# A change to a kernel

A Trainium2 kernel in raw Bass. Each change is traced through the code before it is run; then its result is given, and at the end why.

## The inputs

From the reference program:

~~~python
D_MODEL = 2048
BATCH = 1
SEQ = 256
DEPTH = 2
CTX_LEN = 256
GRID_W = 64
N_EVEN = (DEPTH + 1) // 2
N_ODD = DEPTH // 2
ADA_CHUNKS = 6
NORM_EPS = 1e-6
A_WIDTH = D_MODEL // 2
A_HEAD_DIM = 64
A_HEADS = A_WIDTH // (2 * A_HEAD_DIM)
ROPE_BASE = 10000.0
Q_BLOCK = 128
B_WIDTH = D_MODEL - A_WIDTH
B_HEAD_DIM = 64
B_HEADS = B_WIDTH // B_HEAD_DIM
DECAY_LORA = 64
ICLR_LORA = 64
GATE_LORA = 160
GN_EPS = 64e-5
B_COLS = 3 * B_WIDTH + 2 * DECAY_LORA + 2 * ICLR_LORA + GATE_LORA
IN_COLS = 3 * A_WIDTH + B_COLS
CONV_WIDTH = 31
CONV_CH = D_MODEL
D_FF = 4 * D_MODEL
kernel_name = 'hybrid_diffattn_rwkv7_conformer_dit'
~~~

The reference program's inputs, by name, type and shape:

~~~text
x: float32 [1, 256, 2048]
c: float32 [1, 2048]
ctx: float32 [1, 256, 2048]
c_ctx: float32 [2048]
ada_w: float32 [2, 2048, 12288]
ada_b: float32 [2, 12288]
norm1_g: float32 [2, 2048]
norm2_g: float32 [2, 2048]
mlp_w1: float32 [2, 2048, 8192]
mlp_w2: float32 [2, 8192, 2048]
mix_in_w: float32 [1, 2048, 6560]
mix_out_w: float32 [1, 2048, 2048]
q_norm_g: float32 [1, 64]
k_norm_g: float32 [1, 64]
lambda_q1: float32 [1, 64]
lambda_k1: float32 [1, 64]
lambda_q2: float32 [1, 64]
lambda_k2: float32 [1, 64]
subln_g: float32 [1, 128]
shift_mu: float32 [1, 3488]
decay_w0: float32 [1, 2, 1024]
decay_up: float32 [1, 2, 64, 1024]
iclr_a0: float32 [1, 2, 1024]
iclr_up: float32 [1, 2, 64, 1024]
gate_up: float32 [1, 160, 1024]
k_k: float32 [1, 1024]
k_a: float32 [1, 1024]
r_k: float32 [1, 16, 64]
gn_w: float32 [1, 1024]
gn_b: float32 [1, 1024]
conv_pw1_w: float32 [1, 2048, 4096]
conv_pw1_b: float32 [1, 4096]
conv_dw_w: float32 [1, 31, 2048]
conv_dw_b: float32 [1, 2048]
conv_ln_g: float32 [1, 2048]
conv_ln_b: float32 [1, 2048]
conv_pw2_w: float32 [1, 2048, 2048]
conv_pw2_b: float32 [1, 2048]
~~~

## The kernel

This version passes the check below. Parts that the changes do not touch are left out, as marked.

~~~python
from contextlib import ExitStack
import itertools
import numpy as np
import concourse.bass as bass
from concourse import mybir
ALU = mybir.AluOpType
ACT = mybir.ActivationFunctionType
F32 = mybir.dt.float32
F32R = mybir.dt.float32r
AX_X = mybir.AxisListType.X
P = 128
D = 2048
KT = D // P
SEQ = 256
# ... lines 15 to 20 left out
HEADS = 8
# ... lines 22 to 28 left out
TAPS = 31
PADW = TAPS // 2
# ... lines 31 to 34 left out
LEVELS = 6
HB = P // 2
def shape_constants():
# ... lines 38 to 52 left out
    lev = []
# ... lines 54 to 74 left out
class Steps:
# ... lines 76 to 85 left out
    def link(self, ins):
        self.inc(ins)
        self.wait()
# ... lines 89 to 101 left out
C_HR, C_OR, C_OKA = 10, 13, 16
C_N = 17
PE_F = 7
# ... lines 105 to 115 left out
class Pass:
    def __init__(self, reg, off):
        self.reg, self.off = reg, off
    def n(self, per, c=0):
        return self.reg * per + (self.off * per + c)
    def ds(self, n, first=0):
        return bass.ds(self.reg * n + (self.off * n + first), n)
    def next(self):
        return Pass(self.reg, self.off + 1)
    def last(self):
        return Pass(self.reg, self.off - 1)
# ... lines 127 to 138 left out
        sb("bv", P, SEQ)
# ... lines 140 to 144 left out
        sb("th", P, 2, TOK)
# ... lines 146 to 152 left out
        sb("kd", P, 2, TOK)
# ... lines 154 to 197 left out
def build_trunk(nc, a, out):
    with ExitStack() as top:
        def sb(stack, name, shape, dt=F32):
            return stack.enter_context(nc.sbuf_tensor(name, shape, dt))
        def sem(name):
            return top.enter_context(nc.semaphore(name))
# ... lines 204 to 206 left out
        ps = top.enter_context(nc.psum_tensor("ps", [P, 8, NB], F32))
# ... lines 208 to 214 left out
        part = line[:, 2:4, :]
# ... lines 216 to 218 left out
        ident = sb(top, "ident_t", [P, P])
# ... lines 220 to 271 left out
        rw, at = rwkv_memory(nc)
# ... lines 273 to 296 left out
        COLS = P0_ROWS + P1_ROWS + 2 * 96
# ... lines 298 to 304 left out
        norm_std, norm_xn, tr_ps, tr_ts, tr_hi, tr_lo = (sem(n) for n in ("norm_std", "norm_xn", "tr_ps", "tr_ts", "tr_hi", "tr_lo"))
# ... lines 306 to 319 left out
        def send(sp, src, n, before, between=None):
# ... lines 321 to 370 left out
        def pe_product(pe, m, groups, before_chunk=None, bank_free=None):
            for c in range(NCH):
# ... lines 373 to 376 left out
                for g, (stationary, wc, x_hi, x_lo, dst, opens) in enumerate(groups):
                    if c == 0 and bank_free:
                        bank_free(g)
                    for kk in range(CHUNK):
# ... lines 381 to 387 left out
                        for i, (l, r) in enumerate(seq):
                            mm = pe.matmul(dst, l, r, start=(first and i == 0 and opens), stop=(last and i == 2),
                                           skip_group_check=True)
# ... lines 391 to 409 left out
        def pe_joined(pe, m, base, before_chunk=None, bank_free=None):
            for c in range(NCH):
# ... lines 412 to 415 left out
                for j in range(4):
                    if c == 0 and j == 0:
                        bank_free()
                    for kk in range(CHUNK):
                        k = c * CHUNK + kk
                        both = xa[:, k, :, :].rearrange("p a t -> p (a t)")
                        pe.matmul(ps[:, base + j, :], split_hi[:, c, kk, j * P:(j + 1) * P], both, start=(k == 0), stop=False,
                                  skip_group_check=True)
# ... lines 424 to 426 left out
        def pe_transposes(pe, n0, src, tiles):
            per = NB // (tiles * P)
            for i in range(KT // per):
# ... lines 430 to 432 left out
                for j in range(per):
                    for t in range(tiles):
                        k = i * per + j
                        o = (j * tiles + t) * P
                        tr = pe.transpose(ps[:, n % 4, o:o + P], src[:, t, k * P:(k + 1) * P], ident[:, :])
                tr.then_inc(tr_ps, 1)
        def pe_first_turns(pe, k0, k1):
            for k in range(k0, k1):
                if k >= 4:
                    pe.wait_ge(xt_ok, k - 3)
                for t in range(4):
                    tr = pe.transpose(ps[:, k % 4, t * P:(t + 1) * P], xn4[:, t, k * P:(k + 1) * P], ident[:, :])
# ... lines 445 to 449 left out
        def dve_first_columns(dve, steps, p):
            dve.wait_ge(col_ps, 2 * p + 2)
            for st in range(2):
                for o in (4 * p, 16 + 4 * p):
                    ins = nc.vector.tensor_tensor(mcol[:, 32 * st + o:32 * st + o + 4], ps[:, 6, COLS + 32 * st + o:COLS + 32 * st + o + 4],
# ... lines 455 to 467 left out
        def dve_first_modulate(dve, k0, k1):
            for k in range(k0, k1):
# ... lines 470 to 472 left out
                for n, sh in ((0, 32), (1, 0)):
                    ins = nc.vector.tensor_scalar(tmpa[:, k % 2, n * SEQ:(n + 1) * SEQ], xT[:, k, n * SEQ:(n + 1) * SEQ],
# ... lines 475 to 507 left out
        def act_squares(act, steps, k, count, tiles=range(2)):
# ... lines 509 to 524 left out
        def dve_modulate(dve, n0, col, hi, lo, behind_first):
            g, sh = col
            for c in range(NCH):
                for n in (n0 + 2 * c, n0 + 2 * c + 1):
# ... lines 529 to 531 left out
                    for seg in range(2):
                        k = 2 * (n - n0) + seg
                        ins = nc.vector.tensor_scalar(tmpa[:, n % 2, seg * SEQ:(seg + 1) * SEQ], ps[:, n % 4, seg * SEQ:(seg + 1) * SEQ],
# ... lines 535 to 548 left out
        def act_stats(act, q, x, xn, tiles):
            for t in range(tiles):
                ins = nc.scalar.activation(xn[:, t, :], x[:, t, :], ACT.Square, accum_out=small[:, t:t + 1])
# ... lines 552 to 555 left out
        def dve_scale(dve, q, steps, x, xn, tiles):
            dve.wait_ge(norm_std, q + 1)
            steps.link(nc.vector.reciprocal(small[:, 8:8 + tiles], small[:, 4:4 + tiles]))
            for t in range(tiles):
                ins = nc.vector.tensor_scalar(xn[:, t, :], x[:, t, :], small[:, 8 + t:9 + t], None, ALU.mult)
# ... lines 561 to 737 left out
        def lambda_sums(dve, steps):
# ... lines 739 to 743 left out
            steps.link(nc.vector.tensor_scalar(sub, sub, 1.0 - LAM_INIT, None, ALU.mult))
            nc.vector.memset(lam[:, 6:7], 0.0).then_inc(at_rp, 1)
        def lambda_difference(dve, steps):
            dve.wait_ge(at_lam, 1)
            steps.link(nc.vector.tensor_tensor(lam[:, 4:5], lam[:, 3:4], lam[:, 2:3], ALU.subtract))
            steps.link(nc.vector.tensor_scalar(lam[:, 5:6], lam[:, 4:5], -LAM_INIT, None, ALU.add))
        def col_of(name, i=0, n=1):
            if name in P0:
                return pcol[:, 0, P0[name] + i:P0[name] + i + n]
# ... lines 753 to 767 stand in the diff
        FIRST_PREP = dict(norm=2, a=[2, 7], z=[2, 7], cum=[7, 2, 7, 2])
        def prep_bank(x, kind, n=0):
            banks = (FIRST_PREP if x.off == 0 else PREP)[kind]
            return banks if kind == "norm" else banks[n]
        KEYB, VALB, SOLB = [5, 3], [6, 4], [5, 6, 3, 4]
        GB, SB, QB, OB = [7, 2], [5, 6], [3, 4], [0, 1]
        NST = NSTEP - 1
        ST, EN = [0, P], [P, 0]
        def place(d, j):
            return SCAN[d][j // 2], own_half((j + d) % 2)
        def scores_at(j):
            return rw["scl"][:, :, j - 4, :, :] if j >= 4 else rw["scc"][:, :, j, :, :]
        def strict_scores(b):
            return rw["scl" if b else "scc"][:, :, :, 0, :]
        flat = lambda n: rw[n][:, :, :, :].rearrange("p d c s -> p (d c s)")
        lora_in = flat("ep").rearrange("p (j s t) -> p j s t", j=2, s=2)
        gate_rows = flat("en")[:, 0:2 * (SEQ + 2)].rearrange("p (s t) -> p s t", s=2)
# ... lines 785 to 791 stand in the diff
                for j, r0 in ((1, AW), (2, 2 * AW)):
                    pool.dma_start(R[:, j, :, 1:SEQ + 1], rwkv_d[x.ds(P, r0), :].rearrange("p (s t) -> p s t", s=2)).then_inc(rws["in"], 16)
                pool.dma_start(R[:, 0, 1, 1:SEQ + 1], rwkv_d[x.ds(P), SEQ:TOK]).then_inc(rws["in"], 16)
                pool.dma_start(rw["wup"][0:HD, :, :], a["decay_up"][0].rearrange("d r n -> r d n")[:, :, x.ds(P)]).then_inc(rws["in"], 16)
                pool.dma_start(rw["aup"][:, :], a["iclr_up"][0].rearrange("d r n -> (d r) n")[:, x.ds(P)]).then_inc(rws["in"], 16)
                pool.dma_start(rw["wup"][HD:HD + 1, :, :], a["decay_w0"][:, :, x.ds(P)]).then_inc(rws["in"], 16)
            def load_gate_up(x):
                pool.wait_ge(rws["g_ps"], x.n(1, 1))
                steps.inc_now()
                pool.dma_start(rw["gup"][:, 0, :], a["gate_up"][0, 0:P, x.ds(P)]).then_inc(rws["gin"], 16)
                pool.dma_start(rw["gup"][0:32, 1, :], a["gate_up"][0, P:GATE, x.ds(P)]).then_inc(rws["gin"], 16)
# ... lines 803 to 805 left out
            W, G, T = rws, nc.gpsimd, rw["table"]
            pool.wait_ge(W["cst"], 64)
            t12, kd, o = rw["t12"], rw["kd"], rw["o"]
            bonus = t12[:, 1, 0:SEQ]
            two = lambda x: x.rearrange("p (s t) -> p s t", s=2)
            column = lambda x, c: T[:, x.off, c:c + 1]
            def normalised(x):
# ... lines 813 to 815 left out
                pool.wait_ge(W["bv"], x.n(1, 1))
                steps.link(G.tensor_tensor(mixed, mixed, bonus_val[x.off % 2], ALU.add))
            def gated(x):
                pool.wait_ge(W["gc"], x.n(1, 1))
                G.tensor_tensor(yT[:, HEADS + x.off, :], mixed, gate_val, ALU.mult).then_inc(W["y"], 1)
                pool.wait_ge(W["y"], x.n(1, 2))
            def chunk_decays(x):
                pool.wait_ge(W["prod"], x.n(2, 2))
                for c in range(3):
                    for d in range(2):
                        steps.inc(G.tensor_tensor(rw["pm"][:, d, c, 0:1], rw["ep"][:, d, SCAN[d][c], EN[d]:EN[d] + 1],
                                                  rw["en"][:, d, SCAN[d][c + 1], ST[d]:ST[d] + 1], ALU.mult))
            def bonus_rows(x):
                steps.link(G.tensor_tensor(bonus, kd[:, 0, SEQ:TOK], kd[:, 1, SEQ:TOK], ALU.add))
                steps.link(G.tensor_scalar(bonus, bonus, column(x, C_RK), None, ALU.mult))
                G.tensor_tensor(bonus, bonus, rw["r"][:, :], ALU.mult).then_inc(W["pr"], 1)
                pool.wait_ge(W["pr"], x.n(1, 1))
            def shifted(x, n, src, tmp, dst):
                steps.link(G.tensor_tensor(tmp, src[..., 0:SEQ], src[..., 2:SEQ + 2], ALU.add))
                steps.link(G.tensor_scalar(tmp, tmp, column(x, C_HR + n), None, ALU.mult))
                steps.link(G.tensor_scalar(dst, src[..., 1:SEQ + 1], column(x, C_OR + n), None, ALU.mult))
                return G.tensor_tensor(dst, dst, tmp, ALU.add)
            def shifted_rows(x):
                pool.wait_ge(W["in"], x.n(96, 96))
# ... lines 840 to 845 stand in the diff
                x = Pass(0, i)
                chunk_decays(x)
# ... lines 848 to 856 stand in the diff
                if i == HEADS - 2:
                    gate_bias(pool, 0, 2)
                    for g in range(4):
                        gate_part(pool, 0, 0, 2, g)
        def act_lora_loads(act):
            for j, r0 in enumerate((WL0, AL0)):
                act.dma_start(lora_in[:, j, :, 1:SEQ + 1], rwkv_d[r0:r0 + P, :].rearrange("p (s t) -> p s t", s=2)).then_inc(rws["lora"], 16)
            act.dma_start(gate_rows[:, 0, 1:SEQ + 1], rwkv_d[GL0:GL0 + P, SEQ:TOK]).then_inc(rws["lora"], 16)
            act.dma_start(gate_rows[0:32, 1, 1:SEQ + 1], rwkv_d[GL0 + P:GL0 + GATE, SEQ:TOK]).then_inc(rws["lora"], 16)
        def act_lora_squash(act):
            W = rws
            act.wait_ge(W["init"], 1)
            nc.scalar.activation(rw["th"][:, 0, :], rw["t12"][:, 0, :], ACT.Tanh).then_inc(W["cst2"], 1)
            act.wait_ge(W["cst2"], 1)
            act.dma_start(rw["th"][0:HD, 1, :], rw["th"][HD:P, 0, :]).then_inc(W["th"], 16)
# ... lines 872 to 874 left out
        def act_constant_loads(act):
            for n in ("tri", "blk", "smask", "lmask"):
# ... lines 877 to 883 left out
                act.dma_start(dst, src).then_inc(rws["cst"], 16)
        def rwkv_act(act, steps, attention):
            W, T = rws, rw["table"]
            four = lambda b: ps[:, b, :].rearrange("p (t s) -> p t s", t=4)
            def key_squares(x):
                act.wait_ge(W["k"], x.n(1, 1))
                nc.scalar.activation(rw["t12"][:, 0, :], rw["k"][:, :], ACT.Square, scale=T[:, x.off, C_KK:C_KK + 1]).then_inc(W["sq"], 1)
            def rates(x):
                for d in range(2):
                    act.wait_ge(W["a_ps"], x.n(2, d + 3))
                    nc.scalar.activation(rw["a"][:, d, :], ps[:, prep_bank(x, "a", d), :], ACT.Sigmoid,
                                         bias=T[:, x.off, C_A0 + d:C_A0 + d + 1]).then_inc(W["a"], 1)
# ... lines 896 to 902 left out
            def exponentials(x, ns):
                for n in ns:
                    d, pr = n // 2, n % 2
                    act.wait_ge(W["cum_ps"], x.n(4, n + 1))
# ... lines 907 to 910 left out
                    nc.scalar.activation(rw["en"][:, d, 2 * pr:2 * pr + 2, :], src, ACT.Exp, scale=C_DECAY).then_inc(W["cum"], 1)
            def turned(x):
                for n, dst in enumerate([rw["vt"][:, :, :], rw["kht"][:, 0, :, :], rw["bht"][:, 0, :, :],
                                         rw["kht"][:, 1, :, :], rw["bht"][:, 1, :, :]]):
                    act.wait_ge(W["tr_ps"], x.n(5, n + 1))
                    nc.scalar.activation(dst, four(TRB[n]), ACT.Copy, scale=-1.0 if n in (2, 4) else 1.0).then_inc(W["tr"], 1)
# ... lines 917 to 919 left out
            def deviation(x):
                act.wait_ge(W["epi_ps"], x.n(3, 3))
                if x.off < HEADS - 1:
                    act.wait_ge(W["bv"], x.next().n(1, 1))
                nc.scalar.activation(gn_std, ps[:, EPI, SEQ:TOK], ACT.Sqrt, scale=1.0 / HD, bias=epsc[:, 1:2]).then_inc(W["sqo"], 1)
            def gate_values(x):
# ... lines 926 to 936 stand in the diff
                                     ACT.Copy).then_inc(W["so"], 1)
            def value_inputs(x, b):
                act.wait_ge(W["so_ps"], x.n(8, 3 + b))
                nc.scalar.activation(rw["rx"][:, 4 * b:4 * b + 4, :, 0, :], ps[:, VALB[b], :].rearrange("p (j h k) -> p j h k", h=2, k=HD),
                                     ACT.Copy).then_inc(W["so"], 1)
            def solutions(x, p):
                act.wait_ge(W["so_ps"], x.n(8, 5 + p))
                nc.scalar.activation(rw["uw"][:, 2 * p:2 * p + 2, :, :, :].rearrange("p j h q k -> p (j h q k)"), ps[:, SOLB[p], :],
                                     ACT.Copy).then_inc(W["so"], 1)
            def transitions(x):
                act.wait_ge(W["gg_ps"], x.n(4, 4))
                for d in range(2):
                    nc.scalar.activation(rw["gg"][:, d, :, :], ps[:, GB[d], 0:(NST - 1) * HD].rearrange("p (j k) -> p j k", k=HD),
                                         ACT.Copy).then_inc(W["gg"], 1)
            def state(x, j):
                act.wait_ge(W["st_ps"], x.n(NST, j + 1))
                o = slice(j * HD, (j + 1) * HD)
                if j % 2 == 0:
                    nc.scalar.activation(rw["sp"][:, j, :, :], ps[:, SB[0]:SB[1] + 1, o], ACT.Copy).then_inc(W["sp"], 1)
                else:
                    act.wait_ge(W["pr"], x.n(1, 1))
                    for d in range(2):
                        ins = nc.scalar.activation(rw["sp"][:, j, d, :], ps[:, SB[d], o], ACT.Copy, scale=rw["pm"][:, d, j // 2, 0:1])
                    ins.then_inc(W["sp"], 1)
            def inverse(x, first, last):
# ... lines 962 to 965 left out
                if not last:
                    decays(x.next())
                for k in range(NT_DVE):
# ... lines 969 to 975 left out
                    elif k == 2:
                        value_inputs(x, 0)
                    elif k == 3:
                        value_inputs(x, 1)
                    if 4 <= k < 8 and not last:
# ... lines 981 to 988 stand in the diff
                    key_norm(x.next())
            def scan(x, last):
                for p in range(4):
                    solutions(x, p)
                transitions(x)
                for j in range(NST):
                    state(x, j)
                if not last:
                    turned(x.next())
# ... lines 998 to 1040 left out
        def dve_lora(dve, steps, part):
            W, V = rws, nc.vector
            R, T, cur = rw["rkv"], rw["table"], rw["cur"]
            two = lambda x: x.rearrange("p (s t) -> p s t", s=2)
            kd0 = rw["kd"][:, 0, :]
# ... lines 1046 to 1066 left out
        def rwkv_dve(dve, steps, attention):
# ... lines 1068 to 1070 left out
            two = lambda x: x.rearrange("p (s t) -> p s t", s=2)
            kd0 = rw["kd"][:, 0, :]
            t12 = rw["t12"]
            four = lambda x: x.rearrange("p (t s) -> p t s", t=4)
            EX, IN = [0, 1], [1, 0]
            kd1 = rw["kd"][:, 1, :]
# ... lines 1077 to 1102 left out
            def shift_value(x, part):
                if part == 0:
                    steps.wait()
                    shift_sum(two(kd1), R[:, 2, :, :])
                elif part == 1:
                    shift_half(two(kd1), 2)
                else:
                    shift_mix(two(rw["v"][:, :]), R[:, 2, :, :], two(kd1), 2).then_inc(W["v"], 1)
# ... lines 1111 to 1115 left out
                    steps.inc(V.tensor_scalar(rw["kd"][:, :, :], rw["a"][:, :, :], cur[:, C_KA:C_KA + 1], cur[:, C_OKA:C_OKA + 1], ALU.mult, ALU.add))
# ... lines 1117 to 1119 left out
                    steps.inc(V.tensor_tensor(rw["kd"][:, :, :], rw["kd"][:, :, :], kb, ALU.mult))
# ... lines 1121 to 1134 left out
            def scaled_keys(x, d):
                dve.wait_ge(W["cum"], x.n(4, 2 * d + 2))
# ... lines 1137 to 1140 left out
            def scaled_queries(x):
                for d in range(2):
                    ins = V.tensor_tensor(rw["kx"][:, d, 0:2, 0, :], two(rw["kk"][:, 0:SEQ]), rw["ep"][:, d, 0:2, EX[d]:EX[d] + P], ALU.mult)
                    if d == 0:
                        steps.link(ins)
                ins.then_inc(W["prod"], 1)
            def late_queries(x):
                for d in range(2):
# ... lines 1149 to 1152 left out
                    ins = V.tensor_tensor(rw["kx"][:, d, 2:4, 1, :], two(rw["r"][:, :]), ep[:, 2:4, IN[d]:IN[d] + P], ALU.mult)
                    if d == 0:
                        steps.inc(ins)
                ins.then_inc(W["prod"], 1)
            def mask_early(x):
                m = rw["smask"][:, :, 0:2 * HB].rearrange("p (o s) n -> p o s n", o=1).to_broadcast([P, 2, 2, 2 * HB])
                for h in range(2):
                    dve.wait_ge(W["sc_ps"], x.n(NSC, h + 1))
                    V.tensor_tensor(rw["scc"][:, h, :, :, :].rearrange("p (c s) q t -> p c s (q t)", s=2),
                                    ps[:, EARLY_SC[h], :].rearrange("p (c s n) -> p c s n", c=2, s=2), m, ALU.mult).then_inc(W["sc"], 1)
            def mask_late(x, c, h):
                g = 2 * c + h
                dve.wait_ge(W["sc_ps"], x.n(NSC, 2 + g + 1))
                V.tensor_tensor(rw["scl"][:, h, 2 * c:2 * c + 2, :, :].rearrange("p s q t -> p s (q t)"),
                                ps[:, LATE_SC[c][h], :].rearrange("p (s n) -> p s n", s=2), rw["smask"][:, :, :], ALU.mult).then_inc(W["sc"], 1)
            def masked(x, k):
                lev, b = k // 2, k % 2
                m = rw["lmask"][:, lev, :, :].rearrange("p (o s) t -> p o s t", o=1).to_broadcast([P, 4, 2, HB])
                out = rw["mb"][:, b, :, :].rearrange("p (n s) t -> p n s t", s=2)
                if lev == 0:
                    dve.wait_ge(W["sc"], x.n(NSC, 6 if b else 2))
                    steps.link(V.tensor_tensor(out, strict_scores(b).rearrange("p h (c s) t -> p (h c) s t", s=2), m, ALU.mult))
# ... lines 1175 to 1183 stand in the diff
                V.tensor_tensor(rw["tt"][:, b, :, :], ps[:, ZB[b], :].rearrange("p (j s) -> p j s", s=HB), eye, ALU.add).then_inc(W["tt"], 1)
            def centred(x):
                dve.wait_ge(W["epi_ps"], x.n(3, 2))
                dve.wait_ge(W["o"], x.n(4, 4))
                V.scalar_tensor_tensor(out=rw["o"][:, :], in0=ps[:, EPI, 0:SEQ], scalar=-1.0 / HD, in1=rw["o"][:, :],
                                       op0=ALU.mult, op1=ALU.add).then_inc(W["om"], 1)
# ... lines 1190 to 1195 left out
            def affine(x):
                steps.wait()
                steps.inc(V.tensor_scalar(mixed, mixed, T[:, x.off, C_GW:C_GW + 1], T[:, x.off, C_GB:C_GB + 1], ALU.mult, ALU.add))
            def with_bonus(x):
                steps.wait()
                dve.wait_ge(W["bv"], x.n(1, 1))
                steps.inc(V.tensor_tensor(mixed, mixed, bonus_val[x.off % 2], ALU.add))
            def gated(x):
                dve.wait_ge(W["g_ps"], x.n(1, 2))
                V.tensor_tensor(yT[:, HEADS + x.off, :], mixed, ps[:, EPI, 0:SEQ], ALU.mult).then_inc(W["y"], 1)
            def bonus_values(x):
                dve.wait_ge(W["epi_ps"], x.n(3, 1))
                V.tensor_tensor(bonus_val[x.off % 2], ps[:, EPI, 0:SEQ], rw["v"][:, SEQ:TOK], ALU.mult).then_inc(W["bv"], 1)
            def inverse(x, first, last):
                mask_early(x)
                masked(x, 0)
                if not first:
                    centred(x.last())
# ... lines 1214 to 1230 stand in the diff
                for r in range(2):
                    q = rw["kx"][:, :, 2:4, 1, own_half(r)]
                    V.tensor_tensor(q, ps[:, QB[r], 0:4 * HB].rearrange("p (d t s) -> p d t s", d=2, t=2), q, ALU.add).then_inc(W["o"], 1)
            def scan(x, first, last):
                if last:
                    group_scales(x, first)
                    late_corrections(x)
                    return
                n = x.next()
# ... lines 1240 to 1252 left out
            def outputs(x):
# ... lines 1254 to 1259 left out
                for h in range(2):
                    cross = lambda b: b.rearrange("p (t q s) -> p t q s", t=2, q=2)[:, :, 1 - h, :]
                    o = cross(rw["o"][own_half(h), :])
                    V.tensor_tensor(o, o, cross(ps[own_half(h), OB[1 - h], 0:SEQ]), ALU.add).then_inc(W["o"], 1)
# ... lines 1264 to 1308 left out
        def rwkv_pe(pe, attention):
# ... lines 1310 to 1335 left out
            def decay_sums(x, n):
# ... lines 1337 to 1351 left out
                mm.then_inc(W["cum_ps"], 1)
            def turn(x, n):
# ... lines 1354 to 1358 left out
                for t in range(4):
                    tile = R["v"][:, t * P:(t + 1) * P] if n == 0 else src[:, d, t, :]
                    tr = pe.transpose(ps[:, TRB[n], t * P:(t + 1) * P], tile, ident[:, :])
                tr.then_inc(W["tr_ps"], 1)
            def early_scores(x):
                pe.wait_ge(W["prod"], x.n(2, 1))
                pe.wait_ge(W["tr"], x.n(5, 2))
                for j in range(4):
                    for d in range(2):
                        t, q = place(d, j)
                        for h in range(2):
# ... lines 1370 to 1372 left out
                            if (j, d) == (3, 1):
                                mm.then_inc(W["sc_ps"], 1)
            def late_scores(x, c):
                if c == 0:
                    pe.wait_ge(W["prod"], x.n(2, 2))
                    pe.wait_ge(W["tr"], x.n(5, 5))
                else:
                    pe.wait_ge(W["sc"], x.n(NSC, 1))
                for s in range(2):
                    for d in range(2):
                        t, q = place(d, 4 + 2 * c + s)
                        for h in range(2):
# ... lines 1385 to 1388 left out
                            if (s, d) == (1, 1):
                                mm.then_inc(W["sc_ps"], 1)
            def opened(x, b, first, last):
                pe.wait_ge(W["sc"], x.n(NSC, 6 if b else 2))
                if not first:
                    pe.wait_ge(W["o"], x.last().n(4, 4))
                if b and not last:
                    pe.wait_ge(W["a"], x.next().n(2, 2))
# ... lines 1397 to 1423 stand in the diff
            def variance(x):
                pe.wait_ge(W["sqo"], x.n(2, 1))
                pe.matmul(ps[:, EPI, SEQ:TOK], R["blk"][:, :], R["t12"][:, 0, 0:SEQ], start=True, stop=True).then_inc(W["epi_ps"], 1)
            def gates(x):
                pe.wait_ge(W["gin"], x.n(32, 32))
                pe.wait_ge(W["sqo"], x.n(2, 1 if x.off < HEADS - 1 else 2))
# ... lines 1430 to 1436 left out
            def inverse(x, first, last):
                early_scores(x)
                if not last:
                    rates(x.next(), 0)
# ... lines 1441 to 1444 left out
                if not last:
                    rates(x.next(), 1)
                opened(x, 0, first, last)
                update(x, 0)
                if not first:
                    variance(x.last())
                if not last:
                    decays(x.next(), 0)
                opened(x, 1, first, last)
# ... lines 1454 to 1464 stand in the diff
                            gates(x.last())
                    elif k in (2, 3):
                        value_inputs(x, k - 2, last)
                    elif 4 <= k < 8 and not last:
                        decay_sums(x.next(), k - 4)
# ... lines 1470 to 1472 left out
                    elif k == 9 and not last:
                        key_norm(x.next())
                update(x, NS - 2)
                update(x, NS - 1)
            def turned_keys(x, s):
                for c in range(4):
                    for r in range(2):
                        d = (s + r) % 2
                        t, q = place(d, 2 * c + s)
                        mm = pe.matmul(ps[q, KEYB[s], c * P:(c + 1) * P], R["kx"][:, d, t, 0, q], ident[:, :], start=True, stop=True)
                mm.then_inc(W["so_ps"], 1)
            def value_inputs(x, b, last):
                if b and not last:
                    pe.wait_ge(W["lw"], x.next().n(2, 1))
                for j in range(4 * b, 4 * b + 4):
                    for h in range(2):
                        for d in range(2):
                            t, q = place(d, j)
# ... lines 1491 to 1499 stand in the diff
                    for h in range(2):
                        for d in range(2):
                            q = place(d, j)[1]
                            o = (2 * (j % 2) + h) * P
                            mm = pe.matmul(ps[q, SOLB[p], o:o + P], R["tt"][q, j // 4, 4 * h + j % 4, :],
                                           R["rx"][q, j, h, :, :].rearrange("p q k -> p (q k)"), start=True, stop=True)
                mm.then_inc(W["so_ps"], 1)
            def kept_states(x, d, last):
                if d == 0 and not last:
                    pe.wait_ge(W["lw"], x.next().n(2, 2))
                if d == 1:
                    pe.wait_ge(W["bv"], x.n(1, 1))
                    pe.wait_ge(W["sqo"], x.n(2))
                for h in range(2):
                    eyes = R["eye"][half(h), :].rearrange("p (o s) -> p o s", o=1).to_broadcast([HD, NST - 1, HD])
                    mm = pe.matmul(ps[half(h), GB[d], 0:(NST - 1) * HD].rearrange("p (j k) -> p j k", k=HD), ident[half(h), half(h)], eyes,
# ... lines 1516 to 1525 left out
            def additions(x, js):
                for j in js:
                    for part in range(2):
                        for h in range(2):
                            for d in range(2):
                                t, q = place(d, j)
                                l, r = ((R["kht"][q, d, t, half(h)], R["vt"][q, t, half(h)]), (R["bht"][q, d, t, half(h)], R["uw"][q, j, h, 0, :]))[part]
                                mm = pe.matmul(ps[half(h), SB[d], j * HD:(j + 1) * HD], l, r, start=(j == 0 and part == 0), stop=(part == 1),
                                               skip_group_check=True)
# ... lines 1535 to 1551 left out
            def output_columns(d, j, h, rows):
                t, q = place(d, j)
                o = (t - 2) * P + q.start
                return ps[half(h), OB[rows], o:o + HB]
            def state_outputs(x, j):
                for d in range(2):
                    t, q = place(d, j)
                    for h in range(2):
                        mm = pe.matmul(output_columns(d, j, h, h), R["sp"][half(h), j - 1, d, :], R["kx"][half(h), d, t, 1, q],
                                  start=False, stop=(j >= 6), skip_group_check=True)
                return mm
            def inner_outputs(x, j):
                for part in range(2):
                    for h in range(2):
                        for d in range(2):
                            t, q = place(d, j)
                            l, r = ((R["vt"][q, t, half(h)], 3), (R["uw"][q, j, h, 0, :], 2))[part]
                            rows = q.start // HB
# ... lines 1570 to 1576 stand in the diff
                    pe.wait_ge(W["nrm"], x.next().n(1, 1))
                solutions(x, 2)
                solutions(x, 3)
                pe.wait_ge(W["so"], x.n(8, 6))
                pe.wait_ge(W["gg_ps"], x.n(4, 2))
                additions(x, (0, 2))
                transitions(x, (1, 3))
                pe.wait_ge(W["so"], x.n(8, 8))
# ... lines 1585 to 1760 left out
        def act_rest(act, steps):
# ... lines 1762 to 1808 left out
            def tap_weights(f, taps):
                for t in taps:
                    ins = nc.scalar.activation(tap_weight(f, t), sel[:, :], ACT.Copy, scale=dwc[:, KT - PE_F + f, t:t + 1])
                    if t == TAPS - 1:
                        ins.then_inc(tap_w, 1)
            for n in range(8):
# ... lines 1815 to 1820 left out
                for j in range(4):
                    src = ps[:, 4 + 2 * (n % 2) + j // 2, (j % 2) * SEQ:(j % 2 + 1) * SEQ]
                    bias = col_of("pw1b", (n % 2) * KT + 4 * b + j)
                    if n % 2 == 0:
                        ins = nc.scalar.activation(quad(tmpa[:, :, :])[:, j, :], src, ACT.Identity, bias=bias)
                    else:
                        ins = nc.scalar.activation(gpad[:, 4 * b + j, PADW:PADW + SEQ], src, ACT.Sigmoid, bias=bias)
# ... lines 1828 to 1869 left out
        def dve_rest(dve, steps):
# ... lines 1871 to 1982 left out
            def tap(f, t):
                x, wt = gpad[:, f, t:t + SEQ], dwc[:, f, t:t + 1]
                if t == 0:
                    ins = V.tensor_scalar(cu[:, f, :], x, wt, col_of("dwb", f), ALU.mult, ALU.add)
                else:
                    dve.wait_ge(steps.sem, done[f])
                    ins = V.scalar_tensor_tensor(out=cu[:, f, :], in0=x, scalar=wt, in1=cu[:, f, :], op0=ALU.mult, op1=ALU.add)
# ... lines 1990 to 2055 left out
        def pe_rest(pe):
            stage_end(pe, 3)
            pe.wait_ge(rws["y"], HEADS + 1)
            def two(f):
                return lambda g: f() if g == 0 else None
# ... lines 2061 to 2142 left out
            def quarters_summed(f):
# ... lines 2144 to 2146 left out
                for r in range(4):
                    mm = pe.matmul(ps[32 * r:32 * r + 32, sum_bank(f), SEQ:2 * SEQ], sel[:, :], quarters[:, f % 2, r, :], start=True, stop=True,
                                   skip_group_check=True)
# ... lines 2150 to 2276 left out
        def _(act):
# ... lines 2278 to 2332 left out
            A = at
# ... lines 2334 to 2396 left out
        def _(dve):
# ... lines 2398 to 2457 left out
            A = at
# ... lines 2459 to 2489 left out
            def outputs(i):
# ... lines 2491 to 2494 left out
                for t in range(2):
                    ins = nc.vector.tensor_scalar(A["on"][:, t, :], ps[:, 5, t * P:(t + 1) * P], st[:, 48 + t:49 + t], None, ALU.mult)
# ... lines 2497 to 2530 left out
        def _(pe):
# ... lines 2532 to 2534 left out
            for q in range(ADA_A):
                for c in range(NCH):
                    pe_ada_chunk(pe, q, q, c, q % 2, q - 1 if q >= 2 else None)
                if q == 1:
# ... lines 2539 to 2544 left out
                    for k in range(KT):
                        tr = pe.transpose(ps[:, 7, k * TAPS:(k + 1) * TAPS], dwr[:, k * P:(k + 1) * P], ident[0:TAPS, 0:TAPS])
# ... lines 2547 to 2577 left out
            A = at
            def turned(i):
# ... lines 2580 to 2589 left out
                for t in range(4):
                    tr = pe.transpose(ps[:, 0, t * P:(t + 1) * P], k[:, t, :], ident[:, :])
                tr.then_inc(at_tp, 1)
                for t in range(2):
                    tr = pe.transpose(ps[:, 1, t * P:(t + 1) * P], q[:, t, :], ident[:, :])
# ... lines 2595 to 2605 left out
            def maps_turned(i):
                for t in range(2):
                    pe.wait_ge(at_p, i * 2 + (t + 1))
                    for k in range(4):
                        tr = pe.transpose(ps[:, k // 2, (k % 2) * SEQ + t * P:(k % 2) * SEQ + (t + 1) * P],
# ... lines 2611 to 2623 left out
            def outputs_turned(i):
                pe.wait_ge(at_on, i + 1)
                for t in range(2):
                    tr = pe.transpose(ps[:, 5, SEQ + t * P:SEQ + (t + 1) * P], A["on"][:, t, :], ident[:, :])
# ... lines 2628 to 2678 left out
~~~

## The check

Each version is built for the chip and then run in the instruction-level simulator with its race detector on. The run must end, and the outputs must be finite and agree with the reference within bounds. A version can fail by a data race, a semaphore race, a deadlock, NaN or inf, wrong values, a read of memory that it has not written, or a refusal by the build. The simulator fills memory that was never written with NaN and refuses most reads of bytes that still belong to an earlier tile.

## Change 1, to the kernel above

~~~diff
--- before.py
+++ after.py
@@ -753,15 +753,17 @@
             return pcol[:, 1, P1[name] + i:P1[name] + i + n]
         rws = {n: sem("rw_" + n) for n in (
             "cst", "cst2", "lora", "init", "in", "gin", "k", "sq", "nrm_ps", "nrm", "a_ps", "a", "z_ps", "lw",
-            "cum_ps", "cum", "v", "prod", "tr_ps", "tr", "sc_ps", "sc", "mb", "mt_d", "mbt_ps", "mt_a", "z_lev", "zz", "tt", "th",
+            "cum_ps", "cum", "v", "prod", "tr_ps", "tr", "sc_ps", "sc", "mb", "mt_d", "z_lev", "zz", "tt", "th",
             "so_ps", "so", "gg_ps", "gg", "qx_ps", "o_ps", "o", "st_ps", "sp", "epi_ps", "om", "sqo", "pr",
             "g_ps", "y", "bv", "khd", "rs", "gc")}
-        ZB, MB = [0, 1], [4, 7]
+        ZB = [0, 1]
         NT_DVE = 2 * (LEVELS - 1)
         NS = 2 * LEVELS
         NSC = 6
         EARLY_SC, LATE_SC = [3, 4], [[7, 5], [6, 3]]
         own_half = lambda d: slice(d * HB, (d + 1) * HB)
+        rows32 = lambda e, c: slice(e * HB + c * HB // 2, e * HB + (c + 1) * HB // 2)
+        corner = lambda e, i: ((e + i) % 2, (e + i + 1) % 2)
         TRB = [3, 4, 5, 6, 7]
         EPI = 2
         PREP = dict(norm=3, a=[1, 1], z=[4, 7], cum=[5, 3, 6, 5])
@@ -785,7 +787,7 @@
         def rwkv_pool(pool, steps, first):
             R = rw["rkv"]
             def load_inputs(x):
-                pool.wait_ge(rws["v"], x.n(1, 1))
+                pool.wait_ge(rws["v"], min(x.off, 1))
                 pool.wait_ge(rws["z_ps"], x.n(2, 2))
                 pool.wait_ge(rws["a_ps"], x.n(2, 2))
                 steps.inc_now()
@@ -840,6 +842,14 @@
                 steps.link(shifted(x, 0, R[:, 0, 1, :], kd[:, 1, 0:SEQ], rw["r"][:, :]))
                 shifted(x, 1, R[:, 1, :, :], two(kd[:, 0, :]), two(rw["k"][:, :])).then_inc(W["k"], 1)
                 pool.wait_ge(W["k"], x.n(1, 1))
+            def value_parts(x):
+                kd0, kd1 = two(kd[:, 0, :]), two(kd[:, 1, :])
+                steps.link(G.tensor_tensor(kd1, R[:, 2, :, 0:SEQ], R[:, 2, :, 2:SEQ + 2], ALU.add))
+                steps.link(G.tensor_scalar(kd1, kd1, column(x, C_HR + 2), None, ALU.mult))
+                steps.link(G.tensor_scalar(kd0, R[:, 2, :, 1:SEQ + 1], column(x, C_OR + 2), None, ALU.mult))
+            def value_rows(x):
+                pool.wait_ge(W["bv"], x.last().n(1, 1))
+                G.tensor_tensor(rw["v"][:, :], kd[:, 0, :], kd[:, 1, :], ALU.add).then_inc(W["v"], 1)
             stage_end(pool, 2)
             load_inputs(Pass(0, 1))
             for i in range(HEADS):
@@ -848,9 +858,12 @@
                 bonus_rows(x)
                 if i + 1 < HEADS:
                     shifted_rows(x.next())
+                    value_parts(x.next())
                 load_gate_up(x)
                 if i + 2 < HEADS:
                     load_inputs(Pass(0, i + 2))
+                if i + 1 < HEADS:
+                    value_rows(x.next())
                 if i:
                     normalised(x.last())
                     gated(x.last())
@@ -926,11 +939,11 @@
                 act.wait_ge(W["g_ps"], x.n(1, 2))
                 nc.scalar.activation(gate_val, ps[:, EPI, 0:SEQ], ACT.Copy).then_inc(W["gc"], 1)
             def level_values(x, k):
-                act.wait_ge(W["mb"], x.n(NT_DVE, k + 1))
+                if k < NT_DVE - 2:
+                    act.wait_ge(W["mb"], x.n(NT_DVE - 2, k + 1))
+                else:
+                    act.wait_ge(W["z_lev"], x.n(NS, k + 1))
                 nc.scalar.activation(rw["zz"][:, k % 2, :, :], ps[:, ZB[k % 2], :].rearrange("p (j s) -> p j s", s=HB), ACT.Copy).then_inc(W["zz"], 1)
-            def last_turned(x, b):
-                act.wait_ge(W["mbt_ps"], x.n(2, b + 1))
-                nc.scalar.activation(rw["mt"][:, b, :, :], ps[:, MB[b], :].rearrange("p (j s) -> p j s", s=HB), ACT.Copy).then_inc(W["mt_a"], 1)
             def turned_keys(x, s):
                 act.wait_ge(W["so_ps"], x.n(8, s + 1))
                 nc.scalar.activation(rw["rx"][:, s:NSTEP:2, :, 1, :], ps[:, KEYB[s], :].rearrange("p (c h k) -> p c h k", h=2, k=HD),
@@ -981,8 +994,6 @@
                         exponentials(x.next(), (k - 4,))
                     if k == 7 and not last:
                         key_squares(x.next())
-                    if k >= NT_DVE - 2:
-                        last_turned(x, k - (NT_DVE - 2))
                 if not first:
                     deviation(x.last())
                 if not last:
@@ -1175,9 +1186,18 @@
                 else:
                     dve.wait_ge(W["z_lev"], x.n(NS, k - 1))
                     V.tensor_tensor(out, ps[:, ZB[b], :].rearrange("p (n s t) -> p n s t", s=2, t=HB), m, ALU.mult).then_inc(W["mb"], 1)
-                    dve.wait_ge(W["mb"], x.n(NT_DVE, k - 1))
-                if lev < LEVELS - 1:
-                    V.transpose(rw["mt"][:, b, :, :].rearrange("p j s -> p (j s)"), rw["mb"][:, b, :, :].rearrange("p j s -> p (j s)")).then_inc(W["mt_d"], 1)
+                    dve.wait_ge(W["mb"], x.n(NT_DVE - 2, k - 1))
+                V.transpose(rw["mt"][:, b, :, :].rearrange("p j s -> p (j s)"), rw["mb"][:, b, :, :].rearrange("p j s -> p (j s)")).then_inc(W["mt_d"], 1)
+            def crossed(x, b, last):
+                dve.wait_ge(W["zz"], x.n(NT_DVE, NT_DVE - 1 + b))
+                dve.wait_ge(W["z_lev"], x.n(NS, NT_DVE - 1 + b))
+                z = rw["zz"][:, b, :, :].rearrange("p (i s) t -> p i s t", s=2)
+                m = rw["mt"][:, b, :, :].rearrange("p (i s) t -> p i s t", s=2)
+                for e in range(2):
+                    for o in range(2):
+                        r, c = corner(e, o)
+                        ins = V.transpose(m[rows32(e, c), :, o, rows32(0, r)], z[rows32(e, r), :, o, rows32(0, c)])
+                ins.then_inc(W["mt_d"], 1)
             def solved(x, b):
                 dve.wait_ge(W["z_lev"], x.n(NS, NS - 1 + b))
                 eye = rw["eye"][:, :].rearrange("p (o s) -> p o s", o=1).to_broadcast([P, 8, HB])
@@ -1214,17 +1234,15 @@
                 for c in range(2):
                     for h in range(2):
                         mask_late(x, c, h)
-                for k in range(1, NS):
+                for k in range(1, NT_DVE):
                     masked(x, k)
+                crossed(x, 0, last)
+                crossed(x, 1, last)
                 bonus_values(x)
+                solved(x, 0)
                 if not last:
                     n = x.next()
                     current(n)
-                    dve.wait_ge(W["bv"], x.n(1, 1))
-                    dve.wait_ge(W["k"], n.n(1, 1))
-                    for part in range(3):
-                        shift_value(n, part)
-                solved(x, 0)
                 solved(x, 1)
             def late_corrections(x):
                 dve.wait_ge(W["qx_ps"], x.n(1, 1))
@@ -1397,27 +1415,24 @@
                 pe.matmul(ps[:, ZB[b], :], ident[:, :], strict_scores(b), start=True, stop=False, skip_group_check=True)
             def update(x, k):
                 b = k % 2
-                if k < NT_DVE:
-                    pe.wait_ge(W["mt_d"], x.n(NT_DVE, k + 1))
-                else:
-                    pe.wait_ge(W["mt_a"], x.n(2, b + 1))
+                pe.wait_ge(W["mt_d"], x.n(NS, k + 1))
                 if k >= 2:
                     pe.wait_ge(W["zz"], x.n(NT_DVE, k - 1))
+                if k >= NT_DVE:
+                    for i in range(8):
+                        for e in range(2):
+                            r, c = corner(e, i)
+                            q, t = rows32(e, c), rows32(0, c)
+                            mm = pe.matmul(ps[rows32(e, r), ZB[b], i * HB + t.start:i * HB + t.stop], R["mt"][q, b, i, rows32(0, r)],
+                                           R["zz"][q, b, i, t], start=False, stop=True, skip_group_check=True)
+                    mm.then_inc(W["z_lev"], 1)
+                    return
                 for i in range(8):
                     for e in range(2):
                         z = strict_scores(b)[own_half(e), i // 4, i % 4, :] if k < 2 else R["zz"][own_half(e), b, i, :]
                         mm = pe.matmul(ps[own_half(e), ZB[b], i * HB:(i + 1) * HB], R["mt"][own_half(e), b, i, :], z,
                                        start=False, stop=True, skip_group_check=True)
                 mm.then_inc(W["z_lev"], 1)
-            def turn_last(x, b):
-                pe.wait_ge(W["mb"], x.n(NT_DVE, NT_DVE - 1 + b))
-                pe.wait_ge(W["so"], x.n(8, 4))
-                for j in range(8):
-                    for e in range(2):
-                        h = own_half(e)
-                        mm = pe.matmul(ps[h, MB[b], j * HB:(j + 1) * HB], R["mb"][h, b, j, :], ident[h, h], start=(j == 0), stop=True,
-                                       skip_group_check=True)
-                mm.then_inc(W["mbt_ps"], 1)
             def mean(x):
                 pe.wait_ge(W["o"], x.n(4, 4))
                 pe.matmul(ps[:, EPI, 0:SEQ], R["blk"][:, :], R["o"][:, :], start=True, stop=True).then_inc(W["epi_ps"], 1)
@@ -1454,11 +1469,8 @@
                 if not last:
                     decays(x.next(), 1)
                 turned_keys(x, 0)
-                for k in range(1, NS):
-                    if k >= NT_DVE:
-                        turn_last(x, k - NT_DVE)
-                    if k < NT_DVE:
-                        update(x, k)
+                for k in range(1, NT_DVE):
+                    update(x, k)
                     if k == 1:
                         turned_keys(x, 1)
                         if not first:
@@ -1491,9 +1503,11 @@
                             o = (2 * (j % 4) + h) * HD
                             mm = pe.matmul(ps[q, VALB[b], o:o + HD], scores_at(j)[q, h, 1, :], R["vt"][q, t, half(h)], start=True, stop=True)
                 mm.then_inc(W["so_ps"], 1)
-            def solutions(x, p):
+            def solutions(x, p, last=False):
                 if p == 0:
                     pe.wait_ge(W["so"], x.n(8, 4))
+                    if not last:
+                        pe.wait_ge(W["cum"], x.next().n(4, 4))
                 if p % 2 == 0:
                     pe.wait_ge(W["tt"], x.n(2, p // 2 + 1))
                 for j in (2 * p, 2 * p + 1):
@@ -1570,7 +1584,7 @@
                             mm = pe.matmul(output_columns(d, j, h, rows), l, scores_at(j)[q, h, r, :],
                                            start=(part == 0 and j == 4), stop=(part == 1), skip_group_check=True)
             def scan(x, last):
-                solutions(x, 0)
+                solutions(x, 0, last)
                 solutions(x, 1)
                 kept_states(x, 1, last)
                 if not last:
~~~

### Trace

1. The hunks in order.
- Semaphores `mbt_ps` and `mt_a` and banks `MB` go; `rows32` and `corner` come.
- Pool `load_inputs`: the `v` wait becomes `min(x.off, 1)`.
- Pool gains `value_parts` (reads `R[:, 2]`, writes both halves of `kd`) and `value_rows` (writes `rw["v"]`, increments `v`); both are called for `x.next()`.
- ACT `level_values`: waits on `mb` with 8 per pass for k<8, on `z_lev` for k=8,9. `last_turned` goes.
- DVE `masked`: `mb` count 8 per pass, loop ends at k=9. New `crossed` does 32-row transposes from `zz` to `mt` and increments `mt_d`. The `shift_value` calls and their `bv` and `k` waits go.
- PE `update`: `mt_d` 12 per pass; k=10,11 use 32×32 matmuls into `ZB[b]`. `turn_last` goes.
- PE `solutions(x, 0)` gains a wait on `cum`.

2. Counts, with LEVELS=6, NT_DVE=10, NS=12.
- `mb` increments in `masked` for k=2..9, so 8 per pass. The DVE wait at k=2 is 8x+1 and at k=9 is 8x+8. ACT k=0 waits 8x+1, which `masked(x,2)` gives after reading `ZB[0]`; k=7 waits 8x+8.
- `mt_d` gets 10 from `masked` and 2 from `crossed`, so 12. `update(x,10)` waits 12x+11 and `update(x,11)` waits 12x+12.
- `crossed(x,b)` waits `zz` 10x+9+b. ACT k=8 waits `z_lev` 12x+9, given by `update(x,8)`. ACT k=9 waits 12x+10, given by `update(x,9)`. `update(x,10)` follows on PE, so no cycle forms here.
- `v`: `value_rows` runs for passes 1..7, replacing the seven `shift_value` increments. All counts balance.

3. Are ACT and DVE on `ZB` together? For k<8 ACT copies after the `mb` of DVE's read. Up to k=5 the next DVE read, `masked(k+4)`, needs `update(k+2)`, which waits `zz` k+1; for k=6 and 7 it is `solved`, below. For k=8, DVE's last read of `ZB[0]` is `masked(8)`, before `update(8)` through `mt_d`. `solved` waits `z_lev` 12x+11, after `update(10)`, which waited `zz` 10x+9. The bank has one user at a time.

4. `crossed` and `mt`. The overwrite of `mt[:, b]` waits `z_lev` 12x+9+b, the completion of the last matmul that read it. The four transposes have (e,o) = (0,0): r=0,c=1, read rows 0:32, write rows 32:64; (0,1): read 32:64, write 0:32; (1,0): read 96:128, write 64:96; (1,1): read 64:96, write 96:128. The outputs are disjoint, each has one SBUF input, and shapes are [32,4,32] on both sides. `update` uses `corner(e, i)` with i%2=o and reads `mt[q, b, i, rows32(0,r)]`, exactly the bytes written. On whether a 32×32 transpose may write another quadrant, the Trainium skill does not say, so that legality is open.

5. The 32×32 matmuls. For i=0: e=0 has operands at partition 32 and output 0:32; e=1 has operands at 64 and output 96:128. For i=1: e=0 has operands at 0 and output 32:64; e=1 has operands at 96 and output 64:96. Starts 0/32/64/96 are the tile positions the Trainium skill, "TensorE: Matmul & The Clock Gate", allows. Each output quadrant is always fed from one row tile within this update, so no two row tiles share a bank × quadrant. The earlier `update(8)` completed before, through `zz`. `opened` set the bits over the whole bank, so `start=False` adds. The product is Z[r,c] += Z[r,c]·Z[c,c], restricted to one corner; that it equals the last level depends on `lmask`, whose lines are left out.

6. Waits lost with `turn_last`. The wait `so` 8x+4 remains in `solutions(x,0)`. Banks 4 and 7 are no longer written there. `SOLB` is [5,6,3,4] and `cum` banks are [5,3,6,5]; the new wait `cum` ≥ 4(x+1)+4 puts the solution writes after ACT's exponentials. ACT issues those at k=4..7, before its own `solutions`, so the wait is met without a cycle.

7. `load_inputs`. The DMA overwrites `R[:, 2]`, now read on Pool by `value_parts(x.next())`. Its three reads or follow-ups end in `steps.link`, an increment and a wait, before `load_inputs(Pass(0, i+2))` issues. Pass 0's DVE reader is covered by `stage_end(pool, 2)`, which stands before `load_inputs(Pass(0, 1))`. `value_parts` reads `R[:, 2]` after `shifted_rows` waited `in` at 96x+96. Closed by the links.

8. `value_parts` on `kd`. `kd0` was last read by the final add of `shifted(x,1,...)`, awaited by `pool.wait_ge(W["k"], ...)`. `kd[:, 1, 0:SEQ]` was released by `steps.link(shifted(x, 0, ...))`. `kd[:, 1, SEQ:TOK]` is newly written on Pool. `bonus_rows` read it under a link, and DVE's `scaled_keys` and `late_queries` precede `prod` 2x+2, which `chunk_decays` awaited. This side is ordered.

9. `value_rows` writing `rw["v"]`. In iteration i it is called with i+1 and waits `x.last().n(1, 1)` = i+1. That is the increment of `bonus_values(i)`, which other waits in the passing code read as `bv` at `x.n(1, 1)` = i+1. So DVE's read of `v[:, SEQ:TOK]` is finished. PE's `turn(i, 0)` read of `v` precedes `early_scores(i)` through `tr` 5i+2, then `sc_ps`, then DVE's `mask_early(i)`, which precedes `bonus_values(i)`. The removed DVE code used the same `bv` value. The reader `turn(i+1, 0)` has its waits in lines 1354 to 1358, left out; the `v` count per pass is unchanged.

10. `kd` handed back to DVE. `value_rows` reads both halves of `kd`, and DVE later writes all of `kd` in `V.tensor_scalar(rw["kd"][:, :, :], rw["a"]...)` during `scan`. Before, DVE's own order covered that, together with the removed wait on `k`. Is there a chain now? DVE's waits there are in lines 1111 to 1115 and 1240 to 1252, left out. The printed lines offer one: ACT `state(x, 1)` waits `pr`, but that comes from `bonus_rows`, before `value_parts`, and does not cover `value_rows`. `load_gate_up` and `gin` also precede `value_rows`. `gated(x.last())` follows it and increments `y`, yet no printed DVE line waits on `y` before the `kd` write. PE's `turn(next, 0)` waiting on `v` gives `tr_ps`, but the `kd` write must come before turns 1 to 4, since the scaled keys derive from it, and DVE has no printed wait on `tr`. The diff adds no DVE wait on `v`. On the printed lines the DVE write of `kd` for pass i+1 is ordered after `k` (via `sq`, `nrm_ps`) but not after `value_parts` or `value_rows`, both of which follow `k` on Pool.

11. Could a longer chain save it? DVE `solved(x,b)` depends on `update(10/11)`, whose own waits are on `mt_d` from DVE and `zz` from ACT. ACT `deviation(x.last())` waits `bv`, which comes from DVE. PE `kept_states` waits `bv` and `sqo`, neither from Pool. A wait on `v` did not need to exist on DVE before, since DVE produced it. No printed chain from Pool's `value_rows` reaches DVE ahead of its `kd` write.

12. Deadlock check on Pool. `value_rows` blocks until `bonus_values(i)`, and `normalised(i-1)` and `gated(i-1)` come after. `normalised` already waits `bv`. ACT `gate_values` and PE `mean` order do not show a printed need for `y` before `bonus_values`; `bonus_values` needs `epi_ps` 3i+1, whose producer is left out. No cycle is visible.

13. Weighing. Counts, banks and the corner arithmetic hold. A refusal of the cross-quadrant transpose is possible but unsupported. The firmest finding is step 10: Pool now writes and reads `kd` after incrementing `k`, DVE lost its ownership of that scratch use, and no added line orders DVE's overwrite of `kd` after `value_rows`. The race detector should report this as a data race on `kd` at the first pass boundary.

Verdict before the run: it fails with a data race (chance of passing: 40 in 100).

### Result

The version passed the check.

## Why change 1 passed

A near version failed with a data race:

~~~text
PsumBankConflict: PSUM bank conflict (core 0): Activation READ(ps) and the earlier DVE READ(ps) both use PSUM bank 0, partitions 0-31, and nothing orders them: the earlier instruction is DVE instruction #748 and engine Activation is only synchronized with DVE instructions through #746.
Prior Instruction I-7916 : DVE StreamTranspose wait:S[rw_z_lev]>=9 out=[dt.float32@rw_mt_set+32768:[[1024, 32], [128, 4], [1, 32]]] in=[dt.float32@ps_set+32:[[4096, 32], [128, 4], [1, 32]]] 
[cut]
~~~

From that version to this one:

~~~diff
--- before.py
+++ after.py
@@ -1189,7 +1189,8 @@
                     dve.wait_ge(W["mb"], x.n(NT_DVE - 2, k - 1))
                 V.transpose(rw["mt"][:, b, :, :].rearrange("p j s -> p (j s)"), rw["mb"][:, b, :, :].rearrange("p j s -> p (j s)")).then_inc(W["mt_d"], 1)
-            def crossed(x, b):
+            def crossed(x, b, last):
+                dve.wait_ge(W["zz"], x.n(NT_DVE, NT_DVE - 1 + b))
                 dve.wait_ge(W["z_lev"], x.n(NS, NT_DVE - 1 + b))
-                z = ps[:, ZB[b], :].rearrange("p (i s t) -> p i s t", s=2, t=HB)
+                z = rw["zz"][:, b, :, :].rearrange("p (i s) t -> p i s t", s=2)
                 m = rw["mt"][:, b, :, :].rearrange("p (i s) t -> p i s t", s=2)
                 for e in range(2):
@@ -1236,6 +1237,6 @@
                 for k in range(1, NT_DVE):
                     masked(x, k)
-                crossed(x, 0)
-                crossed(x, 1)
+                crossed(x, 0, last)
+                crossed(x, 1, last)
                 bonus_values(x)
                 solved(x, 0)
~~~

The weakest place is the last level, where `level_values` stops waiting on `mb`. For k=8, 9 ACT copies `ps[:, ZB[k % 2], :]` after only `z_lev` ≥ 12x+9 or 12x+10, a PE count that carries nothing of what DVE does next.

The rule stands in the Trainium skill, "PSUM — Partial Sum Buffer": two engines on one bank × quadrant at once collide, reads against reads included. The message applies the same rule.

In the near version `crossed` read `ps[:, ZB[b], :]` behind the same count. The message shows that DVE transpose with `wait:S[rw_z_lev]>=9`, reading bank 0, partitions 0-31, at `+32`: the case e=0, o=0 of pass 0. The ACT read is likely `level_values` at k=8.

This version reads `rw["zz"][:, b, :, :]`, so `crossed` touches no PSUM, and `dve.wait_ge(W["zz"], x.n(NT_DVE, NT_DVE - 1 + b))` puts that read after ACT's copy. The ACT copy also stood in the starting kernel, where its `mb` wait followed DVE's read of the bank.

The race on `kd` that the trace forecast was not reported; what orders it is not in the printed lines. The cross-quadrant transposes were built and simulated; on a chip, not run.

The trace in hindsight. Step 11 took as fact what no printed line shows: "A wait on `v` did not need to exist on DVE before, since DVE produced it." It assumed that queue order alone covered DVE's later overwrite of `kd`, as did step 10's "DVE's own order covered that". The printed code waits on an engine's own increments: `.then_inc(W["mb"], 1)` then `dve.wait_ge(W["mb"], ...)`, and `.then_inc(W["k"], 1)` then `pool.wait_ge(W["k"], ...)`. The old last reader of `kd1`, `shift_mix(...).then_inc(W["v"], 1)`, signalled through `v`, and `value_rows` increments `v` once per pass in its place. A DVE wait on `v` before the `kd` write is therefore likely, though unprinted.

Step 10 noted that DVE's waits were left out, yet step 13 asserted a race from their absence; the point was open, not found. The counts, bank order and corner indices in steps 2 to 5 recount correctly.

To carry over. When a producer moves to another engine but keeps its semaphore and count, check whether its old engine already waited on that semaphore before calling the hand-back a race. When a wait moves from a reader's semaphore to the matmul's, list every engine that the same count now releases onto that PSUM bank.
